# A change to a kernel

A Trainium2 kernel in Tile. Each change is traced through the code before it is run; then its result is given, and at the end why.

## The inputs

From the reference program:

~~~python
D_MODEL = 1024
BATCH = 1
SEQ = 2048
DEPTH = 1
DEC_BATCH = 1
DEC_SEQ = 32
PAST_LEN = 4096
CHUNK = 64
D_MIX = D_MODEL
W_A = D_MIX // 2
W_B = D_MIX - W_A
H_A = 8
DH_A = W_A // H_A
A_CHUNK = 128
H_B = 8
CONV_K = 31
CONV_STATE = CONV_K - 1
D_IN = 3 * W_A + 3 * W_B
ALPHA = (2 * DEPTH) ** 0.25
BETA = (8 * DEPTH) ** -0.25
LN_EPS = 1e-5
kernel_name = "hymba_gmlp_conformer_stream_step"
_first_inputs = setup_inputs
_narrow_inputs = setup_inputs
_drawn_inputs = setup_inputs
def setup_inputs(seed: int = 0) -> dict:
    key = jax.random.key(seed)
    ks = jax.random.split(key, 16)
    f32 = jnp.float32
    nrm = lambda k, s: jax.random.normal(k, s, dtype=f32)
    return {
        "x_prompt": nrm(ks[0], (BATCH, SEQ, D_MODEL)),
        "x_sample": nrm(ks[1], (DEC_BATCH, DEC_SEQ, D_MODEL)),
        "cache_conv": 0.5 * nrm(ks[2], (DEPTH, DEC_BATCH, CONV_STATE, W_B)),
        "w_in": nrm(ks[3], (DEPTH, D_MODEL, D_IN)) * D_MODEL ** -0.5,
        "a_ln_g": 1.0 + 0.02 * nrm(ks[4], (DEPTH, W_A)),
        "a_ln_b": 0.02 * nrm(ks[5], (DEPTH, W_A)),
        "a_ws": nrm(ks[6], (DEPTH, H_A, A_CHUNK, A_CHUNK)) * (0.5 * A_CHUNK ** -0.5),
        "a_bias": 1.0 + 0.02 * nrm(ks[7], (DEPTH, H_A, A_CHUNK)),
        "b_conv_w": nrm(ks[8], (DEPTH, CONV_K, W_B)) * CONV_K ** -0.5,
        "b_conv_b": 0.02 * nrm(ks[9], (DEPTH, W_B)),
        "b_ln_g": 1.0 + 0.02 * nrm(ks[10], (DEPTH, W_B)),
        "b_ln_b": 0.02 * nrm(ks[11], (DEPTH, W_B)),
        "w_out": nrm(ks[12], (DEPTH, D_MIX, D_MODEL)) * (D_MIX ** -0.5 * BETA),
        "post_ln_g": 1.0 + 0.02 * nrm(ks[13], (DEPTH, D_MODEL)),
        "post_ln_b": 0.02 * nrm(ks[14], (DEPTH, D_MODEL)),
    }
def setup_inputs(seed=0):
    import zlib
    import numpy as np
    out = dict(_first_inputs(seed))
    spreads = {}
    factors = {'a_ln_g': 2.823,
     'a_ln_b': 2.764,
     'a_bias': 8.0,
     'b_conv_b': 8.0,
     'b_ln_g': 8.0,
     'b_ln_b': 8.0,
     'post_ln_g': 2.744,
     'post_ln_b': 2.873}
    for name, (base, spread) in spreads.items():
        noise = np.random.default_rng([zlib.crc32(name.encode()), seed]).standard_normal(out[name].shape)
        drawn = base * np.exp(spread * noise) if base else spread * noise
        out[name] = __import__('jax').numpy.asarray(drawn.astype(out[name].dtype))
    for name, factor in factors.items():
        out[name] = (out[name] * factor).astype(out[name].dtype)
    return out
def setup_inputs(seed=0):
    out = dict(_narrow_inputs(seed))
    wider = {'a_ln_g': 3.18,
     'a_ln_b': 3.18,
     'a_bias': 5.83,
     'b_ln_g': 5.03,
     'b_ln_b': 4.97,
     'post_ln_g': 3.09,
     'post_ln_b': 3.09}
    for name, times in wider.items():
        mean = out[name].mean()
        out[name] = (mean + times * (out[name] - mean)).astype(out[name].dtype)
    return out
def setup_inputs(seed=0):
    import zlib
    import numpy as np
    out = dict(_drawn_inputs(seed))
    spreads = {}
    factors = {}
    for name, (base, spread) in spreads.items():
        noise = np.random.default_rng([zlib.crc32(name.encode()), seed]).standard_normal(out[name].shape)
        drawn = base * np.exp(spread * noise) if base else spread * noise
        out[name] = __import__('jax').numpy.asarray(drawn.astype(out[name].dtype))
    for name, factor in factors.items():
        out[name] = (out[name] * factor).astype(out[name].dtype)
    return out
~~~

## The kernel

This version passes the check below.

~~~python
import bisect
from contextlib import ExitStack
import concourse.bass as bass
import concourse.tile as tile
from concourse import mybir
from concourse._compat import with_exitstack
F32 = mybir.dt.float32
F32R = mybir.dt.float32r
BF16 = mybir.dt.bfloat16
AF = mybir.ActivationFunctionType
ALU = mybir.AluOpType
MUL, ADD, SUB = ALU.mult, ALU.add, ALU.subtract
P = 128
D = 1024
NK = 8
W = 512
NS = 32
TAPS = 31
HIST = TAPS - 1
WMAX = W + NS
ALPHA = 2.0 ** 0.25
EPS = 1e-5
GCOL = [0, 512, 1056, 1568]
GW = [512, 544, 512, 512]
SG = 1
CLEN = [19, 19, 19, 19]
WPRI = -6
WARM = 7
FASTW = 8
VB = 1
VW = {"a_g": 0, "a_b": 4, "c_b": 8, "b_g": 12, "b_b": 16, "cw": 20}
FT = {"u": 0, "ga": 4, "bv": 8, "bg": 12, "gb": 16}
@with_exitstack
def hymba_step_kernel(ctx, tc, xT, xn, xs_n, wall, wsT, abias, vecs, avec, post, cache,
                      y_p, y_s, nc_p, nc_s, nav):
    nc = tc.nc
    sb = ctx.enter_context(tc.tile_pool(name="sb", bufs=1))
    ps = ctx.enter_context(tc.tile_pool(name="ps", bufs=1, space=bass.MemoryType.PSUM))
    dr = ctx.enter_context(tc.tile_pool(name="dr", bufs=1, space=bass.MemoryType.DRAM))
    def when(t):
        tc.cur_priority = int(1000 * t) + 20000
    def tt(out, a, b, op):
        nc.vector.tensor_tensor(out, a, b, op=op)
    def stt(out, a, s, b, op0=MUL, op1=ADD):
        nc.vector.scalar_tensor_tensor(out, a, s, b, op0=op0, op1=op1)
    def gtt(out, a, b, op):
        nc.gpsimd.tensor_tensor(out, a, b, op=op)
    def act(out, in_, func, bias=0.0, scale=1.0):
        nc.scalar.activation(out, in_, func, bias=bias, scale=scale)
    def f(ap):
        return ap.bitcast(F32)
    def work(name):
        return sb.tile([P, WMAX], F32, name=name, tag="t", bufs=10)
    def bank(name):
        return ps.tile([P, W], F32, name=name, tag="g", bufs=6)
    def bcast(ap, n, count):
        return bass.AP(ap.tensor, ap.offset, [[0, n], [1, count]])
    def blocks(g):
        return [(0, 272), (272, 272)] if g == SG else [(0, 512)]
    def ttiles(g):
        r = [(P * t, P) for t in range(4)]
        return r + [(W, NS)] if g == SG else r
    steps, T0, first = [], [0], {}
    def add(kind, n, i):
        first.setdefault((kind, n), len(steps))
        for half in range(2):
            steps.append((kind, n, i, half))
            T0.append(T0[-1] + (1 if kind == "v" else 2))
    for p in range(2):
        for i in range(4):
            add("v", 2 * p, i)
        for i in range(4):
            add("bg", p, i)
            add("bv", p, i)
        for i in range(4):
            add("v", 2 * p + 1, i)
        for kind in ("u", "ga", "gb"):
            for i in range(4):
                add(kind, p, i)
    NSTEP = len(steps)
    TEND = T0[NSTEP]
    todo = {}
    cur = {"h": 0, "t": 0}
    def start(kind, n):
        return T0[first[kind, n]]
    def at(t, fn):
        h = bisect.bisect_left(T0, t)
        assert h > cur["h"] or cur["h"] == 0
        todo.setdefault(h, []).append(fn)
    def chain(t, *fns):
        for j, fn in enumerate(fns):
            if fn is not None:
                when(t + j)
                fn()
    def widx(s):
        kind, n, i, half = s
        return 2 * ((20 if kind == "v" else FT[kind]) + i) + half
    wraw, wsp, wdma = {}, {}, {}
    def load_w(h):
        if h < NSTEP and h not in wraw:
            t = sb.tile([P, W], F32, name=f"wr{h}", tag="wr", bufs=4)
            wdma[h] = nc.sync.dma_start(t, wall[widx(steps[h])])
            wraw[h] = t
    def split_w(h):
        if h < NSTEP and h not in wsp:
            r = wraw[h]
            hi = sb.tile([P, W], F32R, name=f"wh{h}", tag="wh", bufs=4)
            lo = sb.tile([P, W], F32R, name=f"wl{h}", tag="wl", bufs=4)
            nc.scalar.copy(hi, r)
            (tt if h < FASTW else gtt)(lo, r, f(hi), SUB)
            wsp[h] = (hi, lo)
    def after_w(fn, *a):
        with tc.issue_after(wdma[min(cur["h"] + 2, NSTEP - 1)].ins):
            fn(*a)
    xraw, xsp = {}, {}
    def load_x(g, k):
        t = sb.tile([P, WMAX], F32, name=f"xr{g}_{k}", tag="xr", bufs=4)
        nc.sync.dma_start(t[:, : GW[g]], xT[k, :, GCOL[g] : GCOL[g] + GW[g]])
        xraw[g, k] = t
    def split_x(g, k):
        t = sb.tile([P, 2, WMAX], F32R, name=f"xs{g}_{k}", tag="xs", bufs=20)
        r = xraw.pop((g, k))
        w = GW[g]
        nc.scalar.copy(t[:, 0, :w], r[:, :w])
        (tt if g == 0 else gtt)(t[:, 1, :w], r[:, :w], f(t[:, 0, :w]), SUB)
        xsp[g, k] = t
    when(-10)
    warm = ps.tile([P, W], F32, name="warm", tag="c", bufs=2)
    zero = sb.tile([P, W], BF16, name="zero", tag="t", bufs=10)
    nc.vector.memset(zero, 0.0)
    for j in range(WARM):
        nc.tensor.matmul(warm, zero[:, :P], zero, start=(j == 0), stop=(j == WARM - 1))
    load_w(0)
    split_w(0)
    x0 = sb.tile([P, WMAX], F32, name="xr0_0", tag="xr", bufs=4)
    t0 = sb.tile([P, 2, WMAX], F32R, name="xs0_0", tag="xs", bufs=20)
    for c0, c1 in ((0, P), (P, W)):
        nc.sync.dma_start(x0[:, c0:c1], xT[0, :, c0:c1])
        if c0 == 0:
            nc.vector.tensor_copy(t0[:, 0, c0:c1], x0[:, c0:c1])
        else:
            nc.scalar.copy(t0[:, 0, c0:c1], x0[:, c0:c1])
        tt(t0[:, 1, c0:c1], x0[:, c0:c1], f(t0[:, 0, c0:c1]), SUB)
    xsp[0, 0] = t0
    for j in range(1, 4):
        load_w(j)
        load_x(0, j)
        split_w(j)
        split_x(0, j)
    ones = sb.tile([P, P], F32R, name="ones")
    nc.vector.memset(f(ones), 1.0 / W)
    one1 = sb.tile([P, P], F32R, name="one1")
    nc.vector.memset(f(one1), 1.0)
    epst = sb.tile([P, 1], F32, name="epst")
    nc.vector.memset(epst, EPS)
    mhalf = sb.tile([P, 8], F32, name="mhalf")
    nc.vector.memset(mhalf, -0.5)
    hist = sb.tile([P, 4, HIST], F32, name="hist")
    nc.vector.tensor_copy(hist.rearrange("p a b -> p (a b)"), warm[:, : 4 * HIST])
    vec = sb.tile([P, 144], F32, name="vec")
    Asm = sb.tile([P, 4, HIST + NS], F32, name="Asm")
    pgb = sb.tile([P, 2, D], F32, name="pgb")
    wt = sb.tile([P, 8, 2, P], F32R, name="wt")
    Bc = sb.tile([P, 4, P], F32, name="Bc")
    def col(name, i):
        o = VW[name] + i
        return vec[:, o : o + 1]
    setup = {}
    def setup_loads():
        nc.sync.dma_start(vec, vecs)
        wm = sb.tile([P, D], F32, name="wm", tag="A", bufs=5)
        nc.sync.dma_start(wm, wsT)
        bb = sb.tile([P, 4, P], F32, name="bb", tag="A", bufs=5)
        for two in range(2):
            src = bass.AP(abias.tensor, abias.offset + two * P, [[0, 64], [2 * P, 4], [1, P]])
            nc.sync.dma_start(bb[64 * two : 64 * two + 64], src)
        setup["wm"], setup["bb"] = wm.rearrange("p (h q) -> p h q", h=8), bb
    def setup_mask():
        wm = setup["wm"]
        nc.gpsimd.affine_select(wm, wm, pattern=[[0, 8], [1, P]], compare_op=ALU.is_ge,
                                fill=0.0, base=0, channel_multiplier=-1)
    def setup_hi():
        nc.scalar.copy(wt[:, :, 0, :], setup["wm"])
    def setup_lo():
        tt(wt[:, :, 1, :], setup["wm"], f(wt[:, :, 0, :]), SUB)
    def setup_bias():
        bb = setup["bb"]
        for h4 in range(2):
            p = bank(f"wsum{h4}")
            sl = slice(4 * h4, 4 * h4 + 4)
            nc.tensor.matmul(p, one1, wt[:, sl, 0, :], start=True, stop=False)
            nc.tensor.matmul(p, one1, wt[:, sl, 1, :], start=False, stop=True)
            for hh in range(4):
                pr, two = (4 * h4 + hh) // 2, hh % 2
                r = slice(64 * two, 64 * two + 64)
                stt(Bc[r, pr, :], p[r, hh * P : hh * P + P], col("a_b", pr)[r], bb[r, pr, :])
    psum = {}
    def mm_f(h):
        kind, p, i, half = steps[h]
        wh, wl = wsp.pop(h)
        bl = [(g, c0, w) for g in (2 * p, 2 * p + 1) for c0, w in blocks(g)]
        if half == 0:
            psum[0] = [bank(f"f{h}_{b}") for b in range(len(bl))]
        pt = psum[0]
        for kk in range(4):
            k = 4 * half + kk
            hk = wh[:, kk * P : kk * P + P]
            lk = wl[:, kk * P : kk * P + P]
            for part in range(2):
                for b, (g, c0, w) in enumerate(bl):
                    nc.tensor.matmul(pt[b][:, :w], hk, xsp[g, k][:, part, c0 : c0 + w],
                                     start=(k == 0 and part == 0), stop=False)
            for b, (g, c0, w) in enumerate(bl):
                nc.tensor.matmul(pt[b][:, :w], lk, xsp[g, k][:, 0, c0 : c0 + w],
                                 start=False, stop=(k == NK - 1))
        return [(pt[b], g, c0, w) for b, (g, c0, w) in enumerate(bl)]
    def mm_v(h):
        kind, g, i, half = steps[h]
        wh, wl = wsp.pop(h)
        k = 2 * i + half
        tl = ttiles(g)
        if k == 0:
            psum[1] = [bank(f"t{h}_{t}") for t in range(len(tl))]
        pt = psum[1]
        hl = xsp[g, k]
        hi, lo = hl[:, 0, :], hl[:, 1, :]
        for t, (c0, m) in enumerate(tl):
            st, en = (k == 0), (k == NK - 1)
            if m == NS:
                if k == 0:
                    psum[2] = sb.tile([P, NK, 2 * NS], F32R, name=f"ss{h}", tag="t", bufs=10)
                both = psum[2][:, k, :]
                nc.scalar.copy(both.rearrange("p (a b) -> p a b", a=2), f(hl[:, :, c0 : c0 + m]))
                nc.tensor.matmul(pt[t][: 2 * m], both, wh, start=st, stop=False)
                nc.tensor.matmul(pt[t][: 2 * m], both, wl, start=False, stop=en)
                continue
            nc.tensor.matmul(pt[t][:m], hi[:, c0 : c0 + m], wh, start=st, stop=False)
            nc.tensor.matmul(pt[t][:m], hi[:, c0 : c0 + m], wl, start=False, stop=False)
            nc.tensor.matmul(pt[t][:m], lo[:, c0 : c0 + m], wh, start=False, stop=en)
        return [(pt[t], c0, m) for t, (c0, m) in enumerate(tl)]
    Yd = {(g, k): dr.tile([P, WMAX], F32, name=f"yd{g}_{k}") for g in range(4) for k in range(8)}
    def store_y(g, k, src):
        nc.sync.dma_start(Yd[g, k][:, : GW[g]], src)
    At, sig, G = {}, {}, {}
    later = [[], [], [], []]
    def ev_bg(p, i, res):
        for g in (2 * p, 2 * p + 1):
            sig[g, i] = work(f"sg{g}_{i}")
        for q, g, c0, w in res:
            act(sig[g, i][:, c0 : c0 + w], q[:, :w], AF.Sigmoid)
    def ev_bv(p, i, res):
        a = sb.tile([P, HIST + 2 * W + NS], F32, name=f"A{p}_{i}", tag="A", bufs=5)
        At[p, i] = a
        nc.scalar.copy(a[:, :HIST], hist[:, i, :])
        for q, g, c0, w in res:
            e = sig[g, i]
            o = HIST + W * (g % 2) + c0
            wp = min(W, c0 + w) - c0
            tt(a[:, o : o + wp], q[:, :wp], e[:, c0 : c0 + wp], MUL)
            if c0 + w > W:
                tt(Asm[:, i, HIST:], q[:, wp:w], e[:, W:WMAX], MUL)
        nc.scalar.copy(hist[:, i, :], a[:, 2 * W : 2 * W + HIST])
        if i == 3 and p == 1:
            nc.sync.dma_start(nc_p, hist)
        if i == 3 and p == SG // 2:
            nc.sync.dma_start(nc_s, Asm[:, :, NS:])
        if i == 1:
            conv_pair(2 * p, 0, conv_start[2 * p])
        if i == 3:
            conv_pair(2 * p, 2, conv_start[2 * p] + CLEN[2 * p])
            conv_pair(2 * p + 1, 0, conv_start[2 * p + 1])
            conv_pair(2 * p + 1, 2, conv_start[2 * p + 1] + CLEN[2 * p + 1])
    def ccols(g, i):
        o = W * (g % 2)
        return At[g // 2, i][:, o : o + GW[g]]
    def conv_pair(g, i0, t0):
        ii = (i0, i0 + 1)
        acc = {}
        o = W * (g % 2)
        when(t0)
        for i in ii:
            acc[i] = ps.tile([P, W], F32, name=f"c{g}_{i}", tag="c", bufs=2)
            act(acc[i], At[g // 2, i][:, o : o + W], AF.Identity, bias=col("c_b", i), scale=col("cw", 31 * i))
        for j in range(1, TAPS):
            when(t0 + j * CLEN[g] / 32)
            for i in ii:
                a = At[g // 2, i]
                out = acc[i] if j < TAPS - 1 else a[:, o : o + W]
                stt(out, a[:, o + j : o + j + W], col("cw", 31 * i + j), acc[i])
        if g == SG and i0 == 2:
            for i in range(4):
                c0 = o + W
                for s0 in (0, 16):
                    base = Asm[:, i, s0 : s0 + 46]
                    win = bass.AP(base.tensor, base.offset, [list(base.ap[0]), [1, 16], [1, TAPS]])
                    v = VW["cw"] + 31 * i
                    wv = vec[:, v : v + TAPS].unsqueeze(1).to_broadcast([P, 16, TAPS])
                    tmp = sb.tile([P, WMAX], F32, name=f"cs{i}_{s0}", tag="ls", bufs=4)
                    t3 = tmp[:, : 16 * TAPS].rearrange("p (a b) -> p a b", a=16)
                    tt(t3, win, wv, MUL)
                    nc.vector.tensor_reduce(At[g // 2, i][:, c0 + s0 : c0 + s0 + 16], t3,
                                            axis=mybir.AxisListType.X, op=ADD)
                nc.vector.tensor_scalar(At[g // 2, i][:, c0 : c0 + NS],
                    At[g // 2, i][:, c0 : c0 + NS], col("c_b", i), None, op0=ADD)
        if i0 == 2:
            ln_chain(g, t0 + CLEN[g])
    def colsum(g, hl, nm):
        r = []
        for b, (c0, w) in enumerate(blocks(g)):
            p = ps.tile([P, W], F32, name=f"{nm}{g}_{b}", tag="c", bufs=2)
            nc.tensor.matmul(p[:, :w], ones, hl[0][:, c0 : c0 + w], start=True, stop=False)
            nc.tensor.matmul(p[:, :w], ones, hl[1][:, c0 : c0 + w], start=False, stop=True)
            r.append((p, c0, w))
        return r
    def ln_chain(g, h):
        w = GW[g]
        c = [ccols(g, i) for i in range(4)]
        s0, s1 = [sb.tile([P, WMAX], F32, name=f"ls{g}_{j}", tag="ls", bufs=4)[:, :w] for j in range(2)]
        hi, lo = [sb.tile([P, WMAX], F32R, name=f"lr{g}_{j}", tag="ls", bufs=4)[:, :w] for j in range(2)]
        def mean(*ii):
            if 0 in ii:
                mu.extend(colsum(g, (hi, lo), "mu"))
            for i in ii:
                for p, c0, bw in mu:
                    v = c[i][:, c0 : c0 + bw]
                    tt(v, v, p[:, :bw], SUB)
        mu = []
        def sq(t, i):
            act(t, c[i], AF.Square)
        def std():
            for p, c0, bw in colsum(g, (hi, lo), "var"):
                act(s0[:, c0 : c0 + bw], p[:, :bw], AF.Sqrt, bias=epst)
        def inv():
            nc.vector.reciprocal(s0, s0)
        def z(*ii):
            for i in ii:
                tt(c[i], c[i], s0, MUL)
        def sw(*ii):
            for i in ii:
                act(c[i], c[i], AF.Silu, bias=col("b_b", i), scale=col("b_g", i))
        def high(t):
            nc.scalar.copy(hi, t)
        def low(t):
            tt(lo, t, f(hi), SUB)
        def gates():
            fns, later[g] = later[g], None
            for fn in fns:
                fn()
        def run():
            chain(
                h,
                lambda: (tt(s0, c[0], c[1], ADD), tt(s1, c[2], c[3], ADD), tt(s0, s0, s1, ADD),
                         high(s0), low(s0)),
                lambda: (mean(0), sq(s0, 0), mean(1), sq(s1, 1), mean(2, 3), tt(s0, s0, s1, ADD),
                         sq(s1, 2)),
                lambda: (tt(s0, s0, s1, ADD), sq(s1, 3), tt(s0, s0, s1, ADD), high(s0), low(s0)),
                lambda: (std(), inv()),
                lambda: z(0, 1, 2, 3),
                lambda: (sw(0, 1, 2, 3), gates()),
            )
        run()
    S = {}
    waiting = [[], [], [], []]
    def stat_tiles(g, nm, n):
        mv = sb.tile([P, 5, 2], F32, name=f"{nm}mv{g}", tag="mv", bufs=2)
        rs = sb.tile([P, 2, 5], F32, name=f"{nm}rs{g}", tag="rs", bufs=4)
        if n == 5:
            nc.gpsimd.memset(mv, 1.0)
        return mv, rs
    def add_eps(mv, rs, n):
        nc.vector.tensor_scalar(rs[:, 0, :n], mv[:, :n, 1], EPS, None, op0=ADD)
    def rsqrt(rs, n):
        gtt(rs[:, 0, :n], rs[:, 0, :n], mhalf[:, :n], ALU.pow)
    def neg_mean(mv, rs, n):
        nc.vector.scalar_tensor_tensor(rs[:, 1, :n], mv[:, :n, 0], -1.0,
            rs[:, 0, :n], op0=MUL, op1=MUL)
    def ev_v(g, res):
        n = len(res)
        mv, rs = stat_tiles(g, "v", n)
        gv = [work(f"gv{g}_{t}") for t in range(n)]
        for t, (p, c0, m) in enumerate(res):
            if m == NS:
                e = gv[t][:m, :W]
                nc.scalar.copy(e, p[m : 2 * m])
                tt(e, e, p[:m], ADD)
                act(e, e, AF.Gelu)
            else:
                act(gv[t][:m, :W], p[:m], AF.Gelu)
        sp = {}
        def stats():
            for t, (p, c0, m) in enumerate(res):
                st = sb.tile([P, 6], F32, name=f"vst{g}_{t}", tag="st", bufs=4)
                nc.vector.bn_stats(st[:m], gv[t][:m, :W])
                nc.vector.bn_aggr(mv[:m, t, :], st[:m])
            add_eps(mv, rs, n)
        def norm(t):
            m = res[t][2]
            e = gv[t][:m, :W]
            if t % 2 == 0:
                sp[t // 2] = [sb.tile([P, 8, 2, 64], F32R, name=f"v{x}{g}_{t}", tag=f"v{x}", bufs=VB)
                              for x in "hl"]
            act(e, e, AF.Identity, bias=rs[:m, 1, t : t + 1], scale=rs[:m, 0, t : t + 1])
            hi, lo = [x[:m, :, t % 2, :] for x in sp[t // 2]]
            e3 = e.rearrange("p (h c) -> p h c", h=8)
            nc.scalar.copy(hi, e3)
            gtt(lo, e3, f(hi), SUB)
        def spat(u, pr, two):
            ch = res[2 * u : 2 * u + 2]
            m, w = ch[0][2], 64 * len(ch)
            if (u, pr, two) == (0, 0, 0):
                S[g] = sb.tile([P, 4, WMAX], F32, name=f"S{g}", tag="S", bufs=2)
            p = bank(f"sp{g}_{u}_{pr}_{two}")
            for q in range(2):
                h = 2 * (pr + q) + two
                hi, lo = [x[:m, h, : len(ch), :] for x in sp[u]]
                o = p[:w, 256 * q : 256 * q + 256]
                nc.tensor.matmul(o, hi, wt[:m, h], start=True, stop=False)
                nc.tensor.matmul(o, lo, wt[:m, h], start=False, stop=True)
            p4 = p.rearrange("p (q a b) -> p q a b", q=2, a=2)
            for j, (_, c0, _) in enumerate(ch):
                r = slice(64 * j, 64 * j + 64)
                d = S[g][64 * two : 64 * two + 64, pr : pr + 2, c0 : c0 + m]
                nc.scalar.copy(d, p4[r, :, 0, :m])
                tt(d, p4[r, :, 1, :m], d, ADD)
        def spat_affine():
            for pr in range(4):
                s = S[g][:, pr, :W].rearrange("p (t q) -> p t q", t=4)
                b = Bc[:, pr, :].unsqueeze(1).to_broadcast([P, 4, P])
                stt(s, s, col("a_g", pr), b)
                if five:
                    s = S[g][:, pr, W:WMAX]
                    stt(s, s, col("a_g", pr), Bc[:, pr, :NS])
            gates, waiting[g] = waiting[g], None
            for fn in gates:
                fn()
        def new_av():
            m = NS
            ag = sb.tile([P, D], F32, name="ag", tag="A", bufs=5)
            nc.sync.dma_start(ag[:m], bcast(avec, m, D))
            o = gv[4][:m, :W]
            tt(o, o, ag[:m, :W], MUL)
            tt(o, o, ag[:m, W:], ADD)
            nc.sync.dma_start(nav, o)
        five = n == 5
        h = cur["t"]
        chain(
            h + 1,
            stats,
            lambda: (rsqrt(rs, n), neg_mean(mv, rs, n)),
            lambda: (norm(0), norm(1)),
            lambda: (norm(2), norm(3)),
            lambda: (norm(4), new_av()) if five else None,
        )
        units = [(u, pr, two) for u in range(3 if five else 2) for pr in (0, 2) for two in range(2)]
        for j, a in enumerate(units):
            at(h + 6 + 2 * j // 2 + (4 if a[0] else 0), lambda a=a: spat(*a))
        at(h + 6 + len(units) + 4, spat_affine)
    def gated(g, e, i):
        def fn():
            s = S[g][:, i, : GW[g]]
            tt(s, s, e[:, : GW[g]], MUL)
        return fn
    def ev_gate(kind, p, i, res):
        for g in (2 * p, 2 * p + 1):
            e = work(f"{kind}{g}_{i}")
            for q, gg, c0, w in res:
                if gg == g:
                    act(e[:, c0 : c0 + w], q[:, :w], AF.Gelu if kind == "u" else AF.Silu)
            fns = [gated(g, e, i)]
            if kind == "ga":
                fns.append(lambda g=g: store_y(g, i, S[g][:, i, : GW[g]]))
            if waiting[g] is None:
                for fn in fns:
                    fn()
            else:
                waiting[g].extend(fns)
    def ev_gb(p, i, res):
        for g in (2 * p, 2 * p + 1):
            e = work(f"gb{g}_{i}")
            for q, gg, c0, w in res:
                if gg == g:
                    act(e[:, c0 : c0 + w], q[:, :w], AF.Silu)
            def fn(g=g, e=e):
                s = e[:, : GW[g]]
                tt(s, s, ccols(g, i), MUL)
                store_y(g, 4 + i, s)
            if later[g] is None:
                fn()
            else:
                later[g].append(fn)
    wo, yh, R = {}, {}, {}
    def load_wo(k, dh):
        n = 2 * (24 + 4 * dh + k // 2) + k % 2
        r = sb.tile([P, W], F32, name=f"wor{k}_{dh}", tag="wr", bufs=4)
        nc.sync.dma_start(r, wall[n])
        t = sb.tile([P, 2, WMAX], F32R, name=f"wo{k}_{dh}", tag="xs", bufs=20)
        nc.scalar.copy(t[:, 0, :W], r)
        tt(t[:, 1, :W], r, f(t[:, 0, :W]), SUB)
        wo[k, dh] = t
    def load_y(u):
        g, c0 = u // 2, 256 * (u % 2)
        for j in range(4):
            r = sb.tile([P, 2, 256], F32, name=f"yr{u}_{j}", tag="xr", bufs=4)
            for kk in range(2):
                nc.sync.dma_start(r[:, kk, :], Yd[g, 2 * j + kk][:, c0 : c0 + 256])
            hl = [sb.tile([P, 2, 256], F32R, name=f"y{x}{u}_{j}", tag="t", bufs=10) for x in "hl"]
            nc.scalar.copy(hl[0], r)
            gtt(hl[1], r, f(hl[0]), SUB)
            yh[u, j] = hl
    def load_ys():
        r = sb.tile([P, NK, NS], F32, name="yrs", tag="xr", bufs=4)
        for k in range(NK):
            nc.sync.dma_start(r[:, k, :], Yd[SG, k][:, W:WMAX])
        t = sb.tile([P, NK, 2, NS], F32R, name="ys", tag="t", bufs=10)
        nc.scalar.copy(t[:, :, 0, :], r)
        tt(t[:, :, 1, :], r, f(t[:, :, 0, :]), SUB)
        yh["s"] = t
    def load_r(u):
        r = sb.tile([P, 2, D], F32, name=f"r{u}", tag="S", bufs=2)
        if u == "s":
            nc.sync.dma_start(r[:NS, 0, :], xs_n)
        else:
            for t in range(2):
                nc.sync.dma_start(r[:, t, :], xn[256 * u + P * t : 256 * u + P * t + P])
        R[u] = r
    def finish(r, m, parts, dst, tag):
        mv = sb.tile([P, 2], F32, name=f"omv{tag}", tag="omv", bufs=4)
        r1 = sb.tile([P, 1], F32, name=f"or{tag}", tag="or1", bufs=4)
        st = parts["st"]
        nc.vector.bn_aggr(mv[:m], st[:m, : parts["n"], :])
        nc.vector.tensor_scalar(r1[:m], mv[:m, 1:2], EPS, None, op0=ADD)
        gtt(r1[:m], r1[:m], mhalf[:m, :1], ALU.pow)
        for s in (slice(0, W), slice(W, D)):
            stt(r[:, s], r[:, s], mv[:m, 0:1], pgb[:m, 0, s], op0=SUB, op1=MUL)
        for s in parts["out"]:
            stt(r[:, s], r[:, s], r1[:m], pgb[:m, 1, s], op0=MUL, op1=ADD)
            nc.sync.dma_start(dst[:, s], r[:, s])
    def o_tile(u, t, last):
        r = R[u][:, t, :]
        st = sb.tile([P, 3, 6], F32, name=f"ost{u}_{t}", tag="ost", bufs=4)
        n = 0
        for dh in range(2):
            nb = 2 if last and dh else 1
            w = W // nb
            for b in range(nb):
                p = bank(f"o{u}_{t}_{dh}_{b}")[:, :w]
                for k in range(NK):
                    wh, wl = [wo[k, dh][:, x, w * b : w * b + w] for x in range(2)]
                    hi, lo = [x[:, k % 2, P * t : P * t + P] for x in yh[u, k // 2]]
                    nc.tensor.matmul(p, hi, wh, start=(k == 0), stop=False)
                    nc.tensor.matmul(p, hi, wl, start=False, stop=False)
                    nc.tensor.matmul(p, lo, wh, start=False, stop=(k == NK - 1))
                s = slice(W * dh + w * b, W * dh + w * b + w)
                stt(r[:, s], r[:, s], ALPHA, p)
                nc.vector.bn_stats(st[:, n, :], r[:, s])
                n += 1
        out = [slice(0, W), slice(W, W + W // 2), slice(W + W // 2, D)] if last else [slice(0, D)]
        row = 256 * u + P * t
        finish(r, P, {"st": st, "n": n, "out": out}, y_p[row : row + P], f"{u}_{t}")
    def o_sample():
        r = R["s"][:NS, 0, :]
        st = sb.tile([P, 3, 6], F32, name="osts", tag="ost", bufs=4)
        for dh in range(2):
            p = bank(f"os{dh}")
            for k in range(NK):
                both = yh["s"][:, k].rearrange("p a b -> p (a b)")
                for x in range(2):
                    nc.tensor.matmul(p[: 2 * NS], both, wo[k, dh][:, x, :W],
                                     start=(k == 0 and x == 0), stop=(k == NK - 1 and x == 1))
            s = slice(W * dh, W * dh + W)
            stt(r[:, s], r[:, s], ALPHA, p[:NS])
            e = work(f"ro{dh}")[:NS, :W]
            nc.scalar.copy(e, p[NS : 2 * NS])
            tt(r[:, s], r[:, s], e, ADD)
            nc.vector.bn_stats(st[:NS, dh, :], r[:, s])
        finish(r, NS, {"st": st, "n": 2, "out": [slice(0, D)]}, y_s, "s")
    conv_start = {}
    for p in range(2):
        t = start("bg", p) + 17
        for g in (2 * p, 2 * p + 1):
            conv_start[g] = t
            t += 2 * CLEN[g] + (3 if g % 2 == 0 else 0)
    for j in range(4, 8):
        at(j - 3, lambda j=j: (load_x(0, j), split_x(0, j)))
    at(4, lambda: (setup_loads(), setup_mask(), setup_hi(), setup_lo(), setup_bias()))
    at(10, lambda: nc.sync.dma_start(Asm[:, :, :HIST], cache))
    at(30, lambda: nc.sync.dma_start(pgb, bcast(post, P, 2 * D)))
    for k in range(8):
        at(1 + k // 2, lambda k=k: (after_w(load_x, 1, k), split_x(1, k)))
        at(start("v", 2) - 12 + k, lambda k=k: after_w(load_x, 2, k))
        at(start("v", 2) - 8 + k, lambda k=k: split_x(2, k))
        at(start("v", 2) - 4 + k, lambda k=k: after_w(load_x, 3, k))
        at(start("v", 2) + 1 + k // 2, lambda k=k: split_x(3, k))
    for h in range(NSTEP):
        cur["h"], cur["t"] = h, T0[h]
        kind, n, i, half = steps[h]
        when(T0[h] + WPRI)
        for j in range(1, 5):
            load_w(h + j)
        for j in range(1, 4):
            split_w(h + j)
        when(T0[h])
        for fn in todo.pop(h, []):
            when(T0[h])
            fn()
        when(T0[h])
        res = mm_v(h) if kind == "v" else mm_f(h)
        when(T0[h + 1] - 0.5)
        if half == 0:
            continue
        if kind == "bg":
            ev_bg(n, i, res)
        elif kind == "bv":
            ev_bv(n, i, res)
        elif kind == "v" and i == 3:
            ev_v(n, res)
        elif kind in ("u", "ga"):
            ev_gate(kind, n, i, res)
        elif kind == "gb":
            ev_gb(n, i, res)
    assert not todo, todo
    order = [0, 1, 2, 3, "s", 4, 5, 6, 7]
    t = TEND
    for k in range(NK):
        for dh in range(2):
            when(TEND - 8 + k)
            load_wo(k, dh)
    for n, u in enumerate(order):
        when(t - 6)
        load_r(u)
        load_ys() if u == "s" else load_y(u)
        if u == "s":
            when(t)
            o_sample()
            t += 2.7
        else:
            for j in range(2):
                when(t)
                o_tile(u, j, (u, j) == (7, 1))
                t += 4
_INS = ["xT", "xn", "xs_n", "wall", "wsT", "abias", "vecs", "avec", "post", "cache"]
_OUTS = [((2048, 1024), "float32"), ((32, 1024), "float32"), ((128, 120), "float32"),
         ((128, 120), "float32"), ((32, 512), "float32")]
def _layout(i):
    import numpy as np
    c = np.ascontiguousarray
    xp, xs = i["x_prompt"][0], i["x_sample"][0]
    xcat = np.concatenate([xp[:1024], xs, xp[1024:]], axis=0)
    w_in = i["w_in"][0]
    def ft(c0):
        blk = w_in[:, c0 : c0 + 512].reshape(8, 128, 4, 128)
        return blk.transpose(2, 1, 0, 3).reshape(4, 128, 1024)
    wv = w_in[:, 512:1024].reshape(4, 2, 128, 512).transpose(0, 2, 1, 3).reshape(4, 128, 1024)
    wo = i["w_out"][0].reshape(4, 2, 128, 2, 512).transpose(3, 0, 2, 1, 4).reshape(8, 128, 1024)
    wall = np.concatenate([ft(0), ft(1024), ft(1536), ft(2048), ft(2560), wv, wo], axis=0)
    def pv(a):
        return a.reshape(4, 128).T
    cw = i["b_conv_w"][0].reshape(31, 4, 128).transpose(2, 1, 0).reshape(128, 124)
    vecs = np.concatenate([pv(i["a_ln_g"][0]), pv(i["a_ln_b"][0]), pv(i["b_conv_b"][0]),
                           pv(i["b_ln_g"][0]), pv(i["b_ln_b"][0]), cw], axis=1)
    return {
        "xT": c(xcat.T).reshape(8, 128, 2080),
        "xn": c(xp),
        "xs_n": c(xs),
        "wall": c(wall.reshape(32, 128, 2, 512).transpose(0, 2, 1, 3)).reshape(64, 128, 512),
        "wsT": c(i["a_ws"][0].transpose(2, 0, 1)).reshape(128, 1024),
        "abias": c(i["a_bias"][0]),
        "vecs": c(vecs),
        "avec": c(np.concatenate([i["a_ln_g"][0], i["a_ln_b"][0]])),
        "post": c(np.concatenate([i["post_ln_g"][0], i["post_ln_b"][0]])),
        "cache": c(i["cache_conv"][0, 0].reshape(30, 4, 128).transpose(2, 1, 0)),
    }
def kernel(**inputs):
    import numpy as _np
    import concourse.bacc as _bacc
    import concourse.tile as _tile
    from concourse import mybir as _mybir
    from concourse.bass_utils import run_bass_kernel_spmd as _run
    nc = _bacc.Bacc("TRN2", target_bir_lowering=False, num_devices=1,
                     dynamic_dma_scratch_size=4096)
    lay = _layout({k: _np.asarray(v) for k, v in inputs.items()})
    arrays, args = {}, []
    for name in _INS:
        a = lay[name]
        arrays[f"in_{name}_dram"] = a
        args.append(nc.dram_tensor(f"in_{name}_dram", a.shape, _mybir.dt.from_np(a.dtype), kind="ExternalInput").ap())
    for i, (shape, dtype) in enumerate(_OUTS):
        dt = _mybir.dt.from_np(_np.dtype(dtype))
        args.append(nc.dram_tensor(f"out_{i}_dram", shape, dt, kind="ExternalOutput").ap())
    with _tile.TileContext(nc, schedule_with_timeline_sim=True) as tc:
        hymba_step_kernel(tc, *args)
    r = _run(nc, [arrays], core_ids=[0])
    got = [r.results[0][f"out_{i}_dram"] for i in range(len(_OUTS))]
    def hist(a):
        return _np.ascontiguousarray(a.reshape(128, 4, 30).transpose(2, 1, 0)).reshape(1, 1, 30, 512)
    return (got[0].reshape(1, 2048, 1024), got[1].reshape(1, 32, 1024), hist(got[2]),
            hist(got[3]), got[4].reshape(1, 1, 32, 512))
~~~

## The check

Each version is built for the chip and then run in the instruction-level simulator with its race detector on. The run must end, and the outputs must be finite and agree with the reference within bounds. A version can fail by a data race, a semaphore race, a deadlock, NaN or inf, wrong values, a read of memory that it has not written, or a refusal by the build. The simulator fills memory that was never written with NaN and refuses most reads of bytes that still belong to an earlier tile. Tile gives a tile its slot at its first write; tiles of one tag take their slots in the order in which the code first writes them, while other ready work may be reordered; a deadlock over slots is found when the kernel is built. The race detector takes semaphore waits and drains, with what follows from them, as order. Queue order serves between TensorE's matmuls and transposes, except in the row-tile case below; on another engine it does not order a compute instruction's write after an earlier compute instruction's read, whatever the distance. It also counts as data races, when nothing orders them, two engines on one PSUM bank and 32-partition quadrant, reads included; two matmuls from different row tiles of one tiling mode into one bank and quadrant; and two Pool instructions in which different Q7 cores both read or both write the same 16 partitions, the cores being counted from each operand's start partition. A wait on an engine's compute instruction covers its earlier compute instructions. Most reads of SBUF or PSUM bytes last written under another tensor's name are refused, padding included.

## Change 1, to the kernel above

~~~diff
--- before.py
+++ after.py
@@ -160,7 +160,7 @@
     vec = sb.tile([P, 144], F32, name="vec")
     Asm = sb.tile([P, 4, HIST + NS], F32, name="Asm")
     pgb = sb.tile([P, 2, D], F32, name="pgb")
-    wt = sb.tile([P, 8, 2, P], F32R, name="wt")
+    wt = [sb.tile([P, 8, P], F32R, name=f"wt{x}", tag=f"wt{x}", bufs=1) for x in "hl"]
     Bc = sb.tile([P, 4, P], F32, name="Bc")
     def col(name, i):
         o = VW[name] + i
@@ -180,16 +180,16 @@
         nc.gpsimd.affine_select(wm, wm, pattern=[[0, 8], [1, P]], compare_op=ALU.is_ge,
                                 fill=0.0, base=0, channel_multiplier=-1)
     def setup_hi():
-        nc.scalar.copy(wt[:, :, 0, :], setup["wm"])
+        nc.scalar.copy(wt[0], setup["wm"])
     def setup_lo():
-        tt(wt[:, :, 1, :], setup["wm"], f(wt[:, :, 0, :]), SUB)
+        tt(wt[1], setup["wm"], f(wt[0]), SUB)
     def setup_bias():
         bb = setup["bb"]
         for h4 in range(2):
             p = bank(f"wsum{h4}")
             sl = slice(4 * h4, 4 * h4 + 4)
-            nc.tensor.matmul(p, one1, wt[:, sl, 0, :], start=True, stop=False)
-            nc.tensor.matmul(p, one1, wt[:, sl, 1, :], start=False, stop=True)
+            nc.tensor.matmul(p, one1, wt[0][:, sl], start=True, stop=False)
+            nc.tensor.matmul(p, one1, wt[1][:, sl], start=False, stop=True)
             for hh in range(4):
                 pr, two = (4 * h4 + hh) // 2, hh % 2
                 r = slice(64 * two, 64 * two + 64)
@@ -241,6 +241,25 @@
     Yd = {(g, k): dr.tile([P, WMAX], F32, name=f"yd{g}_{k}") for g in range(4) for k in range(8)}
     def store_y(g, k, src):
         nc.sync.dma_start(Yd[g, k][:, : GW[g]], src)
+    Td = {(n, kk): dr.tile([P, 2, W], F32, name=f"td{n}_{kk}") for n in range(1, 5) for kk in range(4)}
+    def wo_rows(k, dh):
+        return wall[2 * (24 + 4 * dh + k // 2) + k % 2]
+    def wo_sums(kk):
+        b = {}
+        for i in range(2):
+            for dh in range(2):
+                t = sb.tile([P, WMAX], F32, name=f"bo{kk}_{i}{dh}", tag="ls", bufs=4)[:, :W]
+                nc.sync.dma_start(t, wo_rows(4 * i + kk, dh))
+                b[i, dh] = t
+        gtt(b[0, 0], b[0, 1], b[0, 0], SUB)
+        gtt(b[0, 1], b[1, 1], b[0, 1], SUB)
+        gtt(b[1, 1], b[1, 1], b[0, 0], SUB)
+        gtt(b[1, 0], b[1, 0], b[1, 1], SUB)
+        for j, (n, t) in enumerate(((1, b[0, 0]), (3, b[0, 1]), (2, b[1, 1]), (4, b[1, 0]))):
+            hl = sb.tile([P, 2, W], F32R, name=f"to{kk}_{n}", tag="v" + "hl"[j % 2], bufs=VB)
+            nc.scalar.copy(hl[:, 0], t)
+            gtt(hl[:, 1], t, f(hl[:, 0]), SUB)
+            nc.sync.dma_start(Td[n, kk], f(hl))
     At, sig, G = {}, {}, {}
     later = [[], [], [], []]
     def ev_bg(p, i, res):
@@ -404,24 +423,23 @@
             e3 = e.rearrange("p (h c) -> p h c", h=8)
             nc.scalar.copy(hi, e3)
             gtt(lo, e3, f(hi), SUB)
-        def spat(u, pr, two):
+        def spat(u, two):
             ch = res[2 * u : 2 * u + 2]
             m, w = ch[0][2], 64 * len(ch)
-            if (u, pr, two) == (0, 0, 0):
+            if (u, two) == (0, 0):
                 S[g] = sb.tile([P, 4, WMAX], F32, name=f"S{g}", tag="S", bufs=2)
-            p = bank(f"sp{g}_{u}_{pr}_{two}")
-            for q in range(2):
-                h = 2 * (pr + q) + two
+            p = bank(f"sp{g}_{u}_{two}")
+            for pr in range(4):
+                h = 2 * pr + two
                 hi, lo = [x[:m, h, : len(ch), :] for x in sp[u]]
-                o = p[:w, 256 * q : 256 * q + 256]
-                nc.tensor.matmul(o, hi, wt[:m, h], start=True, stop=False)
-                nc.tensor.matmul(o, lo, wt[:m, h], start=False, stop=True)
-            p4 = p.rearrange("p (q a b) -> p q a b", q=2, a=2)
+                o = p[:w, P * pr : P * pr + P]
+                for m3, (l, r) in enumerate(((hi, 0), (hi, 1), (lo, 0))):
+                    nc.tensor.matmul(o, l, wt[r][:m, h], start=(pr + m3 == 0), stop=(m3 == 2),
+                                     skip_group_check=True)
+            p3 = p.rearrange("p (a b) -> p a b", a=4)
             for j, (_, c0, _) in enumerate(ch):
                 r = slice(64 * j, 64 * j + 64)
-                d = S[g][64 * two : 64 * two + 64, pr : pr + 2, c0 : c0 + m]
-                nc.scalar.copy(d, p4[r, :, 0, :m])
-                tt(d, p4[r, :, 1, :m], d, ADD)
+                nc.scalar.copy(S[g][64 * two : 64 * two + 64, :, c0 : c0 + m], p3[r, :, :m])
         def spat_affine():
             for pr in range(4):
                 s = S[g][:, pr, :W].rearrange("p (t q) -> p t q", t=4)
@@ -451,10 +469,10 @@
             lambda: (norm(2), norm(3)),
             lambda: (norm(4), new_av()) if five else None,
         )
-        units = [(u, pr, two) for u in range(3 if five else 2) for pr in (0, 2) for two in range(2)]
+        units = [(u, two) for u in range(3 if five else 2) for two in range(2)]
         for j, a in enumerate(units):
-            at(h + 6 + 2 * j // 2 + (4 if a[0] else 0), lambda a=a: spat(*a))
-        at(h + 6 + len(units) + 4, spat_affine)
+            at(h + 6 + 2 * j + (4 if a[0] else 0), lambda a=a: spat(*a))
+        at(h + 6 + 2 * len(units) + 4, spat_affine)
     def gated(g, e, i):
         def fn():
             s = S[g][:, i, : GW[g]]
@@ -490,13 +508,26 @@
                 later[g].append(fn)
     wo, yh, R = {}, {}, {}
     def load_wo(k, dh):
-        n = 2 * (24 + 4 * dh + k // 2) + k % 2
         r = sb.tile([P, W], F32, name=f"wor{k}_{dh}", tag="wr", bufs=4)
-        nc.sync.dma_start(r, wall[n])
+        nc.sync.dma_start(r, wo_rows(k, dh))
         t = sb.tile([P, 2, WMAX], F32R, name=f"wo{k}_{dh}", tag="xs", bufs=20)
         nc.scalar.copy(t[:, 0, :W], r)
-        tt(t[:, 1, :W], r, f(t[:, 0, :W]), SUB)
-        wo[k, dh] = t
+        (tt if k % 2 else gtt)(t[:, 1, :W], r, f(t[:, 0, :W]), SUB)
+        wo[f"B{1 + k // 4}{1 + dh}", k % 4] = (t[:, 0, :W], t[:, 1, :W])
+    def load_t(n, kk):
+        if n < 3:
+            t = sb.tile([P, 2, WMAX], F32R, name=f"t{n}_{kk}", tag="xs", bufs=20)[:, :, :W]
+            nc.sync.dma_start(f(t), Td[n, kk])
+            wo[f"T{n}", kk] = (t[:, 0], t[:, 1])
+            return
+        if n == 3:
+            hl = [sb.tile([P, W], F32R, name=f"t3{x}_{kk}", tag="w" + x, bufs=4) for x in "hl"]
+        else:
+            hl = [sb.tile([P, WMAX], F32R, name=f"t4h_{kk}", tag="xr", bufs=4)[:, :W],
+                  sb.tile([P, W], F32R, name=f"t4l_{kk}", tag="wr", bufs=4)]
+        for x in range(2):
+            nc.sync.dma_start(f(hl[x]), Td[n, kk][:, x])
+        wo[f"T{n}", kk] = hl
     def load_y(u):
         g, c0 = u // 2, 256 * (u % 2)
         for j in range(4):
@@ -530,33 +561,35 @@
         nc.vector.bn_aggr(mv[:m], st[:m, : parts["n"], :])
         nc.vector.tensor_scalar(r1[:m], mv[:m, 1:2], EPS, None, op0=ADD)
         gtt(r1[:m], r1[:m], mhalf[:m, :1], ALU.pow)
+        if parts["out"] == [slice(0, D)] and m == P:
+            nm = sb.tile([P, 1], F32, name=f"on{tag}", tag="on1", bufs=4)
+            stt(nm, mv[:, 0:1], -1.0, r1, op0=MUL, op1=MUL)
+            act(r, r, AF.Identity, bias=nm, scale=r1)
+            tt(r, r, pgb[:, 0], MUL)
+            gtt(r, r, pgb[:, 1], ADD)
+            nc.sync.dma_start(dst, r)
+            return
         for s in (slice(0, W), slice(W, D)):
             stt(r[:, s], r[:, s], mv[:m, 0:1], pgb[:m, 0, s], op0=SUB, op1=MUL)
         for s in parts["out"]:
             stt(r[:, s], r[:, s], r1[:m], pgb[:m, 1, s], op0=MUL, op1=ADD)
             nc.sync.dma_start(dst[:, s], r[:, s])
-    def o_tile(u, t, last):
+    def o_tile(u, t):
         r = R[u][:, t, :]
         st = sb.tile([P, 3, 6], F32, name=f"ost{u}_{t}", tag="ost", bufs=4)
-        n = 0
         for dh in range(2):
-            nb = 2 if last and dh else 1
-            w = W // nb
-            for b in range(nb):
-                p = bank(f"o{u}_{t}_{dh}_{b}")[:, :w]
-                for k in range(NK):
-                    wh, wl = [wo[k, dh][:, x, w * b : w * b + w] for x in range(2)]
-                    hi, lo = [x[:, k % 2, P * t : P * t + P] for x in yh[u, k // 2]]
-                    nc.tensor.matmul(p, hi, wh, start=(k == 0), stop=False)
-                    nc.tensor.matmul(p, hi, wl, start=False, stop=False)
-                    nc.tensor.matmul(p, lo, wh, start=False, stop=(k == NK - 1))
-                s = slice(W * dh + w * b, W * dh + w * b + w)
-                stt(r[:, s], r[:, s], ALPHA, p)
-                nc.vector.bn_stats(st[:, n, :], r[:, s])
-                n += 1
-        out = [slice(0, W), slice(W, W + W // 2), slice(W + W // 2, D)] if last else [slice(0, D)]
+            p = bank(f"o{u}_{t}_{dh}")
+            for k in range(NK):
+                wh, wl = wo[f"B{1 + k // 4}{1 + dh}", k % 4]
+                hi, lo = [x[:, k % 2, P * t : P * t + P] for x in yh[u, k // 2]]
+                nc.tensor.matmul(p, hi, wh, start=(k == 0), stop=False)
+                nc.tensor.matmul(p, hi, wl, start=False, stop=False)
+                nc.tensor.matmul(p, lo, wh, start=False, stop=(k == NK - 1))
+            s = slice(W * dh, W * dh + W)
+            stt(r[:, s], r[:, s], ALPHA, p)
+            nc.vector.bn_stats(st[:, dh, :], r[:, s])
         row = 256 * u + P * t
-        finish(r, P, {"st": st, "n": n, "out": out}, y_p[row : row + P], f"{u}_{t}")
+        finish(r, P, {"st": st, "n": 2, "out": [slice(0, D)]}, y_p[row : row + P], f"{u}_{t}")
     def o_sample():
         r = R["s"][:NS, 0, :]
         st = sb.tile([P, 3, 6], F32, name="osts", tag="ost", bufs=4)
@@ -565,7 +598,7 @@
             for k in range(NK):
                 both = yh["s"][:, k].rearrange("p a b -> p (a b)")
                 for x in range(2):
-                    nc.tensor.matmul(p[: 2 * NS], both, wo[k, dh][:, x, :W],
+                    nc.tensor.matmul(p[: 2 * NS], both, wo[f"B{1 + k // 4}{1 + dh}", k % 4][x],
                                      start=(k == 0 and x == 0), stop=(k == NK - 1 and x == 1))
             s = slice(W * dh, W * dh + W)
             stt(r[:, s], r[:, s], ALPHA, p[:NS])
@@ -574,6 +607,67 @@
             tt(r[:, s], r[:, s], e, ADD)
             nc.vector.bn_stats(st[:NS, dh, :], r[:, s])
         finish(r, NS, {"st": st, "n": 2, "out": [slice(0, D)]}, y_s, "s")
+    Y, yraw, ost = {}, {}, {}
+    BLOCKS = ["A11", "A12", "A22", "S2", "S3", "S1", "S4"]
+    PRODUCTS = [("A11", "B11", "A"), ("A12", "B21", "B"), ("S2", "T2", "A"), ("S3", "T3", "C"),
+                ("S1", "T1", "A"), ("A22", "T4", "C"), ("S4", "B22", "A")]
+    def load_yraw(u):
+        g, c0 = u // 2, 256 * (u % 2)
+        for half in range(2):
+            tag = ("vh", "vl", "wth", "wtl")[2 * (u % 2) + half]
+            r = sb.tile([P, 4, 256], F32, name=f"yr{u}_{half}", tag=tag, bufs=1)
+            for kk in range(4):
+                nc.sync.dma_start(r[:, kk, :], Yd[g, 4 * half + kk][:, c0 : c0 + 256])
+            for t in range(2):
+                yraw[u, f"A{1 + t}{1 + half}"] = r[:, :, P * t : P * t + P]
+    def y_block(u, n):
+        a11, a12, a21, a22 = [yraw[u, f"A{x}"] for x in ("11", "12", "21", "22")]
+        if n == "S2":
+            tt(a22, a21, a22, ADD)
+            tt(a21, a11, a21, SUB)
+            tt(a11, a22, a11, SUB)
+            tt(a12, a12, a11, SUB)
+        raw = {"A11": a11, "A12": a12, "A22": a22, "S1": a22, "S2": a11, "S3": a21, "S4": a12}[n]
+        hl = [sb.tile([P, 4, P], F32R, name=f"y{x}{u}_{n}", tag="t", bufs=10) for x in "hl"]
+        nc.scalar.copy(hl[0], raw)
+        (tt if n in YDVE else gtt)(hl[1], raw, f(hl[0]), SUB)
+        Y[u, n] = hl
+    YDVE = ()
+    def o_product(u, j, t0, final):
+        yn, wn, grp = PRODUCTS[j]
+        if j in (0, 1, 3):
+            psum[grp] = bank(f"o{grp}{u}")
+        if j == 0:
+            for t in range(2):
+                ost[t] = sb.tile([P, 3, 6], F32, name=f"ost{u}_{t}", tag="ost", bufs=4)
+        hi, lo = Y[u, yn]
+        r = R[u]
+        parts = [slice(0, 256), slice(256, W)] if final and j == 6 else [slice(0, W)]
+        for n, cs in enumerate(parts):
+            when(t0 + n / 2)
+            q = psum[grp][:, cs]
+            opens = j in (0, 1, 3)
+            for kk in range(4):
+                wh, wl = wo[wn, kk]
+                for m, (l, w) in enumerate(((hi, wh), (hi, wl), (lo, wh))):
+                    nc.tensor.matmul(q, l[:, kk], w[:, cs], start=(opens and kk + m == 0),
+                                     stop=(kk == 3 and m == 2), skip_group_check=True)
+            when(t0 - 1)
+            t, dh = ((0, 0), (0, 0), (1, 0), (1, 1), (1, 1), (1, 0), (0, 1))[j]
+            c = slice(W * dh + cs.start, W * dh + cs.stop)
+            if j in (0, 2, 3, 6):
+                stt(r[:, t, c], r[:, t, c], ALPHA, q)
+            else:
+                tt(r[:, t, c], r[:, t, c], q, ADD)
+            when(t0 + 1 + n / 2)
+            if j in (1, 4, 5, 6):
+                nc.vector.bn_stats(ost[t][:, dh + n, :], r[:, t, c])
+        if j in (5, 6):
+            split = final and j == 6
+            out = [slice(0, W), slice(W, W + W // 2), slice(W + W // 2, D)] if split else [slice(0, D)]
+            row = 256 * u + P * t
+            finish(r[:, t, :], P, {"st": ost[t], "n": 2 + split, "out": out}, y_p[row : row + P],
+                   f"{u}_{t}")
     conv_start = {}
     for p in range(2):
         t = start("bg", p) + 17
@@ -585,6 +679,8 @@
     at(4, lambda: (setup_loads(), setup_mask(), setup_hi(), setup_lo(), setup_bias()))
     at(10, lambda: nc.sync.dma_start(Asm[:, :, :HIST], cache))
     at(30, lambda: nc.sync.dma_start(pgb, bcast(post, P, 2 * D)))
+    for kk, t in enumerate((27, 34, 76, 84)):
+        at(t, lambda kk=kk: after_w(wo_sums, kk))
     for k in range(8):
         at(1 + k // 2, lambda k=k: (after_w(load_x, 1, k), split_x(1, k)))
         at(start("v", 2) - 12 + k, lambda k=k: after_w(load_x, 2, k))
@@ -619,13 +715,12 @@
         elif kind == "gb":
             ev_gb(n, i, res)
     assert not todo, todo
-    order = [0, 1, 2, 3, "s", 4, 5, 6, 7]
     t = TEND
     for k in range(NK):
         for dh in range(2):
             when(TEND - 8 + k)
             load_wo(k, dh)
-    for n, u in enumerate(order):
+    for u in (0, 1, "s"):
         when(t - 6)
         load_r(u)
         load_ys() if u == "s" else load_y(u)
@@ -636,8 +731,33 @@
         else:
             for j in range(2):
                 when(t)
-                o_tile(u, j, (u, j) == (7, 1))
+                o_tile(u, j)
                 t += 4
+            for kk in range(4):
+                when(TEND + 2 + 8 * u + kk)
+                load_t((2, 4)[u], kk)
+                load_t(3, kk) if u == 0 else None
+    for kk in range(4):
+        when(t - 2)
+        load_t(1, kk)
+    units = [2, 3, 4, 5, 6, 7]
+    blocks_y = [(u, n) for u in units for n in BLOCKS]
+    ready, used = 0, set()
+    for i, u in enumerate(units):
+        when(t - 3)
+        load_r(u)
+        for j in range(7):
+            while ready < len(blocks_y) and ready - len(used) < 5:
+                v, n = blocks_y[ready]
+                if (v, "A11") not in yraw:
+                    when(t - 9 + j)
+                    load_yraw(v)
+                when(t + j - 5)
+                y_block(v, n)
+                ready += 1
+            o_product(u, j, t + j, u == units[-1])
+            used.add((u, PRODUCTS[j][0]))
+        t += 7
 _INS = ["xT", "xn", "xs_n", "wall", "wsT", "abias", "vecs", "avec", "post", "cache"]
 _OUTS = [((2048, 1024), "float32"), ((32, 1024), "float32"), ((128, 120), "float32"),
          ((128, 120), "float32"), ((32, 512), "float32")]
~~~

### Trace

1. Hunks in order.
- `wt` becomes two `[P,8,P]` F32R tiles, tags `wth`, `wtl`, one slot each; the setup reads follow.
- New DRAM tiles `Td`; `wo_sums` uses four `ls` tiles, GpSimd subtractions, splits in `vh`/`vl` (`VB = 1`), stores to `Td`.
- `spat` packs four column groups into one `g` bank with a single `start`; its times are stretched.
- `load_wo` is rekeyed to `B11..B22`; new `load_t` uses tags `xs`, `wh`, `wl`, `xr`, `wr`.
- `finish` gains a ScalarE/GpSimd path with tag `on1`; `o_tile` loses its split; `o_sample` is rekeyed.
- New `load_yraw` (`vh`, `vl`, `wth`, `wtl`), `y_block` (`t`), `o_product` (banks A, B, C of `g`).
- `wo_sums` at 27, 34, 76, 84; new tail for units 2 to 7.

2. `spat`. Does one `start` serve four groups? Only `pr + m3 == 0` sets it. The Trainium skill, PSUM — Partial Sum Buffer, states that a first matmul clears the bits of the whole bank on the quadrants written, and that later groups on disjoint columns find them clear and overwrite. All groups write `p[:w]` with the same `w` (128, or 64 for the sample), columns `128*pr`, 512 in all. Each group overwrites once and adds twice: hi·wh, hi·wl, lo·wh. The copy reads `p3[r,:,:m]`, all written. Only lo·wl is dropped, a second-order term.

3. Times. `T0` per `p`: v 0–8, bg/bv 8–40, v 40–48, u/ga/gb 48–96; `TEND` = 192. For g=0, `h` = 7: `spat` at 13, 15, 21, 23, affine at 7+6+8+4 = 25, equal to the old value. For g=1, `h` = 47: 53, 55, 61, 63, 65, 67, affine at 69. For g=3 the affine is at 161, below 192. The assertion in `at` is satisfied.

4. `wo_sums` algebra, with `b[i,dh]` = B(1+i)(1+dh). `b00` = B12−B11 = T1. `b01` = B22−B12 = T3. `b11` = B22−T1 = T2. `b10` = B21−T2 = T4. Each old value is read before it is replaced. The pairing (1,b00), (3,b01), (2,b11), (4,b10) agrees. All GpSimd operands are SBUF tiles starting at partition 0, so each core keeps its own 16 partitions.

5. Slots of `wo_sums`. `vh`/`vl` at 27 and 34: `sp[1]` of g=0 is last read by `spat` at 23, and g=1's `sp` comes at 47. At 76 and 84 the last reader is `spat` at 67. Each `to` tile is released by its own store.
`ls` has four slots and `wo_sums` takes all four. `ln_chain(0)` is traced at `ev_bv(0,3)`, step time 38, after the sums of 27 (step 28) and 34, and those depend on `wall` and the `vh`/`vl` slots. The `cs` and `ln_chain(1)` tiles follow in the same call. The sums at 76 and 84 wait for their release. The last readers, `z`, `colsum` and the addition that reads `s1`, need `c` banks, `At` and `ls` slots only. The deferred `gates` do not touch `ls`. No cycle forms, only delay.

6. `o_product` algebra. `y_block` order: A11, A12, A22 are split from raw before `S2` runs. Then a22 = A21+A22 = S1, a21 = A11−A21 = S3, a11 = S1−A11 = S2, a12 = A12−S2 = S4.
With P1=A11B11, P2=A12B21, P3=S4B22, P4=A22T4, P5=S1T1, P6=S2T2, P7=S3T3:
- r00 gets P1 (j0, α) and P2 (j1): C11.
- r10 gets P1+P6 (j2, α) and bank C = P7+P4 (j5).
- r11 gets P7 (j3, α) and bank A = P1+P6+P5 (j4).
- r01 gets P1+P6+P5+P3 (j6, α).

Is the sign on P4 right? Scalar test: A = (1,2;3,4), B = (5,6;7,8). S1=7, S2=6, S3=−2, S4=−4; T1=1, T3=2, T2=7, T4=0. T4=0 hides the sign, so take B21=9, T4=2. C21 = 15+36 = 51; 5+42−4+8 = 51. C22 = 50 = −4+5+42+7. C12 = 22 = 54−32. C11 = 5+18 = 23. All four agree. α is applied once per quadrant, on its first update. Rows `256u+P*t` and Yd halves `4*half+kk` match the block names.

7. Reads inside a group. Bank A is read by VectorE after j0, j2 and j4 while matmuls follow without `start`. The same page allows a synchronised read of a partial sum; Tile orders the two engines on one bank. The bits set at j0 cover all 512 columns, so both halves of the final j6 add. In the final unit the two halves share a bank and are serialised likewise.

8. Statistics. j1 writes `ost[0][:,0]`, j4 `ost[1][:,1]`, j5 `ost[1][:,0]`, j6 `ost[0][:,1]`, plus slot 2 on the split, with n = 3. `bn_aggr` reads only written slots, each taken after the last update of its columns. The split gives counts 512, 256, 256, the counts of the removed `last` branch; `bn_stats` rows carry six values, and how `bn_aggr` weighs them the Trainium skill does not say. The new path computes r·r1 − mean·r1, then gain and bias. `y_s` has m = 32 and keeps the old path.

9. Tail slots.
- `xs`, 20 slots: 16 `wo` + T2 (4) = 20. T1 needs four more. B12 (k 0–3, dh 1) is absent from `PRODUCTS`, so it is released after `o_sample`, which is traced before `load_t(1,·)`. 12+4+4 = 20.
- T3 holds `wh`, `wl` (4 each), free after the main loop.
- T4 lo holds all `wr`; the `wor` tiles are written earlier and released by their splits.
- T4 hi holds all four `xr` slots from the u=1 trip. The loop order is `(0, 1, "s")`. In trip u=1, `load_t((2,4)[1], kk)` = `load_t(4, kk)` writes `t4h_0..3`, tag `xr`, `bufs=4`.

10. Does any `xr` tile come after those four? Trip "s" calls `load_ys()`, whose `r = sb.tile([P, NK, NS], F32, name="yrs", tag="xr", bufs=4)` is written later in code order, so it takes a slot after `t4h_0..3`. A slot frees when a `t4h` tile has its last reader: `("A22","T4","C")` in unit 7. Unit 7 needs `R[7]`, tag `S`, two slots. The order is `r0, r1, rs, r2, r3…`. `rs` is released only by `o_sample`, which needs `ys`, which needs `yrs`. With `rs` holding one slot, r2 to r7 could still rotate through the other. T1, however, needs four `xs` slots. The 20 are held by B11, B21, B22, T2 (read in unit 7) and B12, whose last reader is `o_sample`. Unit 2's j4 needs T1, and j5 of unit 7 follows it through the `t` and `S` slots. The cycle: `yrs` waits on `t4h`, released in unit 7; unit 7 waits on T1; T1 waits on B12; B12 waits on `o_sample`; `o_sample` waits on `yrs`. This corrects step 9: B12's release never comes. Priorities cannot break it, since first writes within a tag keep code order.

11. Remainder. `t` (10 slots): the lookahead holds at most five blocks of two tiles. `yraw` alternates `vh/vl` and `wth/wtl`, 4096 bytes each, matching. Space grows only by `on1`.

12. The arithmetic and the PSUM bits check out. The slot cycle of step 10 holds on every schedule and is met at build time, before any simulation. The version should fail with a deadlock over the `xr` and `xs` slots.

Verdict before the run: it deadlocks (chance of passing: 5 in 100).

### Result

The version deadlocked.

~~~text
DeadlockException: Deadlock detected!
Tile yr4_0_6264 (needed by I-6265, InstDMACopy from kernel.py::620) is waiting for a slot of tag 'vh' of pool 'sb' (bufs=1); all of that tag's slots are held by yr2_0_6011.
Tile yr5_0_6431 (needed by I-6432, InstDMACopy from kernel.py::620) is waiting for a slot of tag 'wth' of pool 'sb' (bufs=1); all of that tag's slots are held by yr3_0_6097.
Tile yr4_1_6269 (needed by I-6270, InstDMACopy from kernel.py::620) is waiting for a slot of tag 'vl' of pool 'sb' (bufs=1); all of that tag's slots are held by yr2_1_6016.
Tile yr5_1_6436 (needed by I-6437, InstDMACopy from kernel.py::620) is waiting for a slot of tag 'wtl' of pool 'sb' (bufs=1); all of that tag's slots are held by yr3_1_6102.
Tile t1_0_6000 (needed by I-6001, InstDMACopy from kernel.py::520) is waiting for a slot of tag 'xs' of pool 'sb' (bufs=20); all of that tag's slots are held by t2_0_5729, t2_1_5735, t2_2_5741, t2_3_5747, wo0_0_5488, wo0_1_5493, wo1_0_5498, wo1_1_5503, wo2_0_5508, wo2_1_5513, wo3_0_5518, wo3_1_5523, wo4_0_5528, wo4_1_5533, wo5_0_5538, wo5_1_5543, wo6_0_5548, wo6_1_5553, wo7_0_5558, wo7_1_5563.
Tile yrs_5934 (needed by I-5935, InstDMACopy from kernel.py::544) is waiting for a slot of tag 'xr' of pool 'sb' (bufs=4); all of that tag's slots are held by t4h_0_5916, t4h_1_5920, t4h_2_5924, t4h_3_5928.
Tile r3_6205 (needed by I-6206, InstDMACopy from kernel.py::555) is waiting for a slot of tag 'S' of pool 'sb' (bufs=2); all of that tag's slots are held by r2_6008, rs_5932.
If the tiles on a line above must be live at the same time, raise bufs= for their tag or give some of them another tag.
  line 810, in kernel: with _tile.TileContext(nc, schedule_with_timeline_sim=True) as tc:
~~~

## Trying a fix

Step 10 found this cycle: `yrs` waits for `xr`, held by `t4h_0` to `t4h_3`; `t1_0` waits for the 20 `xs` slots; `r3` waits behind `rs` and `r2`. The `yr4` and `yr5` lines are followers. `ys` must be loaded before T4, and the trip order decides that.

~~~diff
--- before.py
+++ after.py
@@ -721,5 +721,5 @@
             when(TEND - 8 + k)
             load_wo(k, dh)
-    for u in (0, 1, "s"):
+    for u in (0, "s", 1):
         when(t - 6)
         load_r(u)
~~~

`yrs` now precedes the `yr1` tiles and `t4h` in `xr`. `o_sample` and both `o_tile(1, j)` then finish without T4, free the four B12 tiles for T1 and release `rs`; `xs` stays at 12 + 4 + 4 = 20. In `t`, `ys`, `ro` and the unit 1 tiles reuse slots freed by unit 0. No space is added. The remaining risk is a fault in the untested seven-product tail, in its rounding or its reads inside a PSUM group. Chance of passing: 86 in 100.

The patched version passed the check.

The run confirms that the one-line patch cures the fault: `yrs` precedes `t4h` in `xr`, and T4 stays in the loop. The patched version was not run on a chip. Only unit 1's place before the sample is given up; moving `load_t(4, kk)` behind the loop would also put `yrs` before `t4h`. The forecast's "`ys`, `ro` and the unit 1 tiles reuse slots freed by unit 0" is too strong: unit 0 takes eight of ten `t` slots, and two stay free for `ys` and `ro0`.

## Why change 1 failed

The rule is Tile's, stated in the check: tiles of one tag are first written in code order, whatever their priorities. A tile that needs a full tag waits for the last reader of one of the holders, and if the last reader of every holder depends on the waiting tile, the build finds a deadlock.

Before the change, `load_ys` came late in that tag as well, but every tail tile of the tag was a staging buffer, released by its own split.

On a chip. The build stops while the instructions are being ordered, so no program exists and nothing reaches a chip.

The trace in hindsight. Step 10 decided it. Its "r2 to r7 could still rotate through the other" is false for the failing version: unit 2's split tiles take `t` slots only after `ys`, which waits for `yrs`. The message agrees: `yr2_0` is still held, although its last reader, the S3 block, is the fifth, and five blocks fit ten `t` slots. So unit 2 stalled before its T1 product, and the cycle also closes through tag `t`.

Step 9's "it is released after `o_sample`" was corrected in step 10. In the patched version B12's last reader is `o_tile(1, 1)`.

Step 11's "Space grows only by `on1`" holds for SBUF alone; DRAM gains 16 `Td` tiles of 524,288 bytes each.

Step 8 left the `bn_aggr` weighting of 512, 256, 256 open. The patched version keeps it, with the single `start` in `spat`, the PSUM reads inside a group and the `wo_sums` times 27, 34, 76 and 84, and passes in the simulator. Step 5's "No cycle forms" is thereby borne out for this build. No second fault showed.

To carry over. When a change parks long-lived tiles in a tag and they fill all its `bufs`, list every tile of that tag written later in code order. Check whether the last reader of every holder depends on that tile, including through the slots or the first-write order of another tag.
